# Pre-splitting the last weight chunk of the mixer input projection during the first FFN, with a DRAM store and an SBUF refetch

A Trainium2 kernel in Tile, reviewed for correctness before it was run.

## The reference

~~~python
import math
import jax, jax.numpy as jnp
from jax import lax
import numpy as np
D_MODEL = 2048
BATCH = 1
SEQ = 256
DEPTH = 1
DEC_BATCH = 8
DEC_SEQ = 1
PAST_LEN = 2048
PAGE_SIZE = 128
HEAD_DIM = 64
ATT_WIDTH = D_MODEL // 2
N_Q_HEADS = ATT_WIDTH // HEAD_DIM
N_KV_HEADS = 4
GQA_GROUP = N_Q_HEADS // N_KV_HEADS
KV_WIDTH = N_KV_HEADS * HEAD_DIM
RWKV_WIDTH = D_MODEL - ATT_WIDTH
RWKV_HEADS = RWKV_WIDTH // HEAD_DIM
WINDOW = 128
BLOCK = 128
N_BUCKETS = 32
MAX_DISTANCE = 128
DECAY_LORA = 64
AAA_LORA = 64
GATE_LORA = 128
D_FF = 5504
ATT_COLS = ATT_WIDTH + 2 * KV_WIDTH
SHIFT_COLS = 3 * RWKV_WIDTH + DECAY_LORA + AAA_LORA + GATE_LORA
IN_COLS = ATT_COLS + SHIFT_COLS
RMS_EPS = 1e-5
GN_EPS = 64e-5
FFN_RES = 0.5
kernel_name = "hymba_swa_sink_rwkv7_macaron_step"
def rmsnorm(x, g):
    xf = x.astype(jnp.float32)
    y = xf * lax.rsqrt(jnp.mean(xf * xf, axis=-1, keepdims=True) + RMS_EPS)
    return (y * g.astype(jnp.float32)).astype(x.dtype)
def swiglu(x, wg, wu, wd):
    return (jax.nn.silu(x @ wg) * (x @ wu)) @ wd
def t5_bucket(dist):
    n = jnp.maximum(dist, 0)
    max_exact = N_BUCKETS // 2
    nf = jnp.maximum(n, 1).astype(jnp.float32)
    large = max_exact + (jnp.log(nf / max_exact) / math.log(MAX_DISTANCE / max_exact)
                         * (N_BUCKETS - max_exact)).astype(jnp.int32)
    large = jnp.minimum(large, N_BUCKETS - 1)
    return jnp.where(n < max_exact, n, large)
def sink_attention(q, k, v, dist, valid, rel_bias, sinks):
    bias = rel_bias.astype(jnp.float32)[t5_bucket(dist)]
    bias = jnp.transpose(bias, (2, 0, 1)).reshape(N_KV_HEADS, GQA_GROUP, *dist.shape)
    s = jnp.einsum('...qhgd,...khd->...hgqk', q, k).astype(jnp.float32) * (HEAD_DIM ** -0.5) + bias
    s = jnp.where(valid[..., None, None, :, :], s, -jnp.inf)
    sink = sinks.astype(jnp.float32).reshape(N_KV_HEADS, GQA_GROUP)[:, :, None, None]
    m = jnp.maximum(jnp.max(s, axis=-1, keepdims=True), sink)
    p = jnp.exp(s - m)
    denom = jnp.sum(p, axis=-1, keepdims=True) + jnp.exp(sink - m)
    return jnp.einsum('...hgqk,...khd->...qhgd', (p / denom).astype(v.dtype), v)
def swa_prompt(q, k, v, rel_bias, sinks):
    B, S = q.shape[:2]
    nb = S // BLOCK
    qb = q.reshape(B, nb, BLOCK, N_KV_HEADS, GQA_GROUP, HEAD_DIM)
    pad = ((0, 0), (BLOCK, 0), (0, 0), (0, 0))
    kp = jnp.pad(k, pad).reshape(B, nb + 1, BLOCK, N_KV_HEADS, HEAD_DIM)
    vp = jnp.pad(v, pad).reshape(B, nb + 1, BLOCK, N_KV_HEADS, HEAD_DIM)
    kc = jnp.concatenate([kp[:, :-1], kp[:, 1:]], axis=2)
    vc = jnp.concatenate([vp[:, :-1], vp[:, 1:]], axis=2)
    qi = jnp.arange(BLOCK)[:, None]
    kj = jnp.arange(2 * BLOCK)[None, :]
    dist = BLOCK + qi - kj
    blk = jnp.arange(nb)[:, None, None]
    valid = (dist >= 0) & (dist <= WINDOW) & ((blk > 0) | (kj >= BLOCK))
    o = sink_attention(qb, kc, vc, dist, valid, rel_bias, sinks)
    L = min(WINDOW, S)
    return o.reshape(B, S, ATT_WIDTH), k[:, S - L:], v[:, S - L:]
def swa_decode(q, k, v, k_buf, v_buf, rel_bias, sinks):
    B, T = q.shape[:2]
    L = k_buf.shape[1]
    kc = jnp.concatenate([k_buf.astype(k.dtype), k], axis=1)
    vc = jnp.concatenate([v_buf.astype(v.dtype), v], axis=1)
    qi = jnp.arange(T)[:, None]
    kj = jnp.arange(L + T)[None, :]
    dist = L + qi - kj
    valid = (dist >= 0) & (dist <= WINDOW)
    o = sink_attention(q.reshape(B, T, N_KV_HEADS, GQA_GROUP, HEAD_DIM), kc, vc, dist, valid, rel_bias, sinks)
    return o.reshape(B, T, ATT_WIDTH), kc[:, -L:], vc[:, -L:]
def wkv_scan(S0, r, logw, k, v, kk, a):
    xs = tuple(jnp.swapaxes(t, 0, 1) for t in (r, logw, k, v, kk, a))
    def step(S, inp):
        r_t, lw_t, k_t, v_t, kk_t, a_t = inp
        sa = jnp.einsum('bhij,bhj->bhi', S, -kk_t)
        S = (S * jnp.exp(lw_t)[:, :, None, :] + sa[..., None] * (kk_t * a_t)[:, :, None, :]
             + v_t[..., None] * k_t[:, :, None, :])
        return S, jnp.einsum('bhij,bhj->bhi', S, r_t)
    S, ys = lax.scan(step, S0.astype(jnp.float32), xs)
    return S, jnp.swapaxes(ys, 0, 1)
def rwkv_time_mix(proj, shift0, wkv0, mu, w0, w2, a0, a2, g2, k_k, k_a, r_k, ln_w, ln_b):
    f32 = jnp.float32
    B, T = proj.shape[:2]
    prev = jnp.concatenate([shift0[:, None].astype(proj.dtype), proj[:, :-1]], axis=1)
    xm = (proj + mu * (prev - proj)).astype(f32)
    o1, o2, o3 = RWKV_WIDTH, 2 * RWKV_WIDTH, 3 * RWKV_WIDTH
    o4, o5 = o3 + DECAY_LORA, o3 + DECAY_LORA + AAA_LORA
    r, k, v = xm[..., :o1], xm[..., o1:o2], xm[..., o2:o3]
    wl, al, gl = xm[..., o3:o4], xm[..., o4:o5], xm[..., o5:]
    w = -jax.nn.softplus(-(w0.astype(f32) + jnp.tanh(wl) @ w2.astype(f32))) - 0.5
    logw = -jnp.exp(w)
    a = jax.nn.sigmoid(a0.astype(f32) + al @ a2.astype(f32))
    g = jax.nn.sigmoid(gl) @ g2.astype(f32)
    kk = k * k_k.astype(f32)
    k = k * (1.0 + (a - 1.0) * k_a.astype(f32))
    hs = lambda t: t.reshape(B, T, RWKV_HEADS, HEAD_DIM)
    r, logw, k, v, kk, a = hs(r), hs(logw), hs(k), hs(v), hs(kk), hs(a)
    kk = kk / jnp.maximum(jnp.sqrt(jnp.sum(kk * kk, axis=-1, keepdims=True)), 1e-12)
    S, y = wkv_scan(wkv0, r, logw, k, v, kk, a)
    mean = jnp.mean(y, axis=-1, keepdims=True)
    var = jnp.mean((y - mean) ** 2, axis=-1, keepdims=True)
    yn = ((y - mean) * lax.rsqrt(var + GN_EPS)).reshape(B, T, RWKV_WIDTH) * ln_w.astype(f32) + ln_b.astype(f32)
    bonus = jnp.sum(r * k * r_k.astype(f32), axis=-1, keepdims=True) * v
    out = (yn + bonus.reshape(B, T, RWKV_WIDTH)) * g
    return out, proj[:, -1], S
def trunk_layer(x, attend, shift0, wkv0, lp):
    (n1, f1g, f1u, f1d, nm, w_in, sinks, mu, w0, w2, a0, a2, g2,
     k_k, k_a, r_k, ln_w, ln_b, w_out, n2, f2g, f2u, f2d) = lp
    B, T = x.shape[:2]
    x = x + FFN_RES * swiglu(rmsnorm(x, n1), f1g, f1u, f1d)
    h = rmsnorm(x, nm)
    proj = h @ w_in
    q = proj[..., :ATT_WIDTH].reshape(B, T, N_Q_HEADS, HEAD_DIM)
    k = proj[..., ATT_WIDTH:ATT_WIDTH + KV_WIDTH].reshape(B, T, N_KV_HEADS, HEAD_DIM)
    v = proj[..., ATT_WIDTH + KV_WIDTH:ATT_COLS].reshape(B, T, N_KV_HEADS, HEAD_DIM)
    o_att, k_buf, v_buf = attend(q, k, v, sinks)
    o_rwkv, shift, S = rwkv_time_mix(proj[..., ATT_COLS:], shift0, wkv0, mu, w0, w2, a0, a2, g2,
                                     k_k, k_a, r_k, ln_w, ln_b)
    mixed = jnp.concatenate([o_att, o_rwkv.astype(o_att.dtype)], axis=-1)
    x = x + mixed @ w_out
    x = x + FFN_RES * swiglu(rmsnorm(x, n2), f2g, f2u, f2d)
    return x, k_buf, v_buf, S, shift
def setup_inputs(seed: int = 0) -> dict:
    key = jax.random.key(seed)
    ks = jax.random.split(key, 32)
    f32 = jnp.float32
    nrm = lambda k, shape, s: s * jax.random.normal(k, shape, f32)
    L_win = min(WINDOW, PAST_LEN)
    ramp = (jnp.arange(RWKV_WIDTH, dtype=f32) / (RWKV_WIDTH - 1)) ** 0.85
    return {
        "x_prompt": nrm(ks[0], (BATCH, SEQ, D_MODEL), 1.0),
        "x_sample": nrm(ks[1], (DEC_BATCH, DEC_SEQ, D_MODEL), 1.0),
        "cache_k": nrm(ks[2], (DEPTH, DEC_BATCH, L_win, N_KV_HEADS, HEAD_DIM), 1.0),
        "cache_v": nrm(ks[3], (DEPTH, DEC_BATCH, L_win, N_KV_HEADS, HEAD_DIM), 1.0),
        "state_wkv": nrm(ks[4], (DEPTH, DEC_BATCH, RWKV_HEADS, HEAD_DIM, HEAD_DIM), 0.5),
        "state_shift": nrm(ks[5], (DEPTH, DEC_BATCH, SHIFT_COLS), 1.0),
        "rel_bias": nrm(ks[6], (N_BUCKETS, N_Q_HEADS), 0.5),
        "ffn1_norm": 1.0 + nrm(ks[7], (DEPTH, D_MODEL), 0.02),
        "ffn1_w_gate": nrm(ks[8], (DEPTH, D_MODEL, D_FF), D_MODEL ** -0.5),
        "ffn1_w_up": nrm(ks[9], (DEPTH, D_MODEL, D_FF), D_MODEL ** -0.5),
        "ffn1_w_down": nrm(ks[10], (DEPTH, D_FF, D_MODEL), D_FF ** -0.5),
        "mix_norm": 1.0 + nrm(ks[11], (DEPTH, D_MODEL), 0.02),
        "w_in": nrm(ks[12], (DEPTH, D_MODEL, IN_COLS), D_MODEL ** -0.5),
        "attn_sinks": nrm(ks[13], (DEPTH, N_Q_HEADS), 0.5),
        "shift_mu": jax.random.uniform(ks[14], (DEPTH, SHIFT_COLS), f32),
        "decay_w0": -6.0 + 5.0 * ramp[None, :] + nrm(ks[15], (DEPTH, RWKV_WIDTH), 0.05),
        "decay_w2": nrm(ks[16], (DEPTH, DECAY_LORA, RWKV_WIDTH), 0.1 * DECAY_LORA ** -0.5),
        "aaa_a0": nrm(ks[17], (DEPTH, RWKV_WIDTH), 0.1),
        "aaa_a2": nrm(ks[18], (DEPTH, AAA_LORA, RWKV_WIDTH), AAA_LORA ** -0.5),
        "gate_g2": nrm(ks[19], (DEPTH, GATE_LORA, RWKV_WIDTH), GATE_LORA ** -0.5),
        "key_k": 0.85 + nrm(ks[20], (DEPTH, RWKV_WIDTH), 0.02),
        "key_a": 1.0 + nrm(ks[21], (DEPTH, RWKV_WIDTH), 0.02),
        "bonus_r_k": nrm(ks[22], (DEPTH, RWKV_HEADS, HEAD_DIM), 0.1),
        "ln_x_w": 1.0 + nrm(ks[23], (DEPTH, RWKV_WIDTH), 0.02),
        "ln_x_b": nrm(ks[24], (DEPTH, RWKV_WIDTH), 0.02),
        "w_out": nrm(ks[25], (DEPTH, D_MODEL, D_MODEL), D_MODEL ** -0.5),
        "ffn2_norm": 1.0 + nrm(ks[26], (DEPTH, D_MODEL), 0.02),
        "ffn2_w_gate": nrm(ks[27], (DEPTH, D_MODEL, D_FF), D_MODEL ** -0.5),
        "ffn2_w_up": nrm(ks[28], (DEPTH, D_MODEL, D_FF), D_MODEL ** -0.5),
        "ffn2_w_down": nrm(ks[29], (DEPTH, D_FF, D_MODEL), D_FF ** -0.5),
        "final_norm": 1.0 + nrm(ks[30], (D_MODEL,), 0.02),
    }
def reference(x_prompt, x_sample, cache_k, cache_v, state_wkv, state_shift, rel_bias,
              ffn1_norm, ffn1_w_gate, ffn1_w_up, ffn1_w_down, mix_norm, w_in, attn_sinks,
              shift_mu, decay_w0, decay_w2, aaa_a0, aaa_a2, gate_g2, key_k, key_a, bonus_r_k,
              ln_x_w, ln_x_b, w_out, ffn2_norm, ffn2_w_gate, ffn2_w_up, ffn2_w_down, final_norm):
    xp, xs = x_prompt, x_sample
    B = x_prompt.shape[0]
    kp_l, vp_l, sp_l, shp_l = [], [], [], []
    ks_l, vs_l, ss_l, shs_l = [], [], [], []
    for l in range(DEPTH):
        lp = (ffn1_norm[l], ffn1_w_gate[l], ffn1_w_up[l], ffn1_w_down[l], mix_norm[l], w_in[l],
              attn_sinks[l], shift_mu[l], decay_w0[l], decay_w2[l], aaa_a0[l], aaa_a2[l], gate_g2[l],
              key_k[l], key_a[l], bonus_r_k[l], ln_x_w[l], ln_x_b[l], w_out[l],
              ffn2_norm[l], ffn2_w_gate[l], ffn2_w_up[l], ffn2_w_down[l])
        shift0 = jnp.zeros((B, SHIFT_COLS), x_prompt.dtype)
        wkv0 = jnp.zeros((B, RWKV_HEADS, HEAD_DIM, HEAD_DIM), jnp.float32)
        xp, kp, vp, sp, shp = trunk_layer(
            xp, lambda q, k, v, s: swa_prompt(q, k, v, rel_bias, s), shift0, wkv0, lp)
        xs, kd, vd, sd, shd = trunk_layer(
            xs, lambda q, k, v, s, l=l: swa_decode(q, k, v, cache_k[l], cache_v[l], rel_bias, s),
            state_shift[l], state_wkv[l], lp)
        kp_l.append(kp); vp_l.append(vp); sp_l.append(sp); shp_l.append(shp)
        ks_l.append(kd); vs_l.append(vd); ss_l.append(sd); shs_l.append(shd)
    y_prompt = rmsnorm(xp, final_norm)
    y_sample = rmsnorm(xs, final_norm)
    new_k_prompt = jnp.stack(kp_l, 0)
    new_v_prompt = jnp.stack(vp_l, 0)
    new_wkv_prompt = jnp.stack(sp_l, 0)
    new_shift_prompt = jnp.stack(shp_l, 0)
    new_k_sample = jnp.stack(ks_l, 0)
    new_v_sample = jnp.stack(vs_l, 0)
    new_wkv_sample = jnp.stack(ss_l, 0)
    new_shift_sample = jnp.stack(shs_l, 0)
    return (y_prompt, y_sample, new_k_prompt, new_v_prompt, new_wkv_prompt, new_shift_prompt,
            new_k_sample, new_v_sample, new_wkv_sample, new_shift_sample)
_drawn_inputs = setup_inputs
def setup_inputs(seed=0):
    import zlib
    import numpy as np
    out = dict(_drawn_inputs(seed))
    spreads = {}
    factors = {'ffn1_norm': 4.411,
     'attn_sinks': 199.236,
     'decay_w2': 8.0,
     'key_k': 27.502,
     'ln_x_w': 39.762,
     'ln_x_b': 38.82,
     'ffn2_norm': 7.82,
     'final_norm': 20.67,
     'rel_bias': 24.164,
     'bonus_r_k': 3.372}
    for name, (base, spread) in spreads.items():
        noise = np.random.default_rng([zlib.crc32(name.encode()), seed]).standard_normal(out[name].shape)
        drawn = base * np.exp(spread * noise) if base else spread * noise
        out[name] = __import__('jax').numpy.asarray(drawn.astype(out[name].dtype))
    for name, factor in factors.items():
        out[name] = (out[name] * factor).astype(out[name].dtype)
    return out
~~~

## The kernel before

This version passed the check below.

Parts that the change does not touch are left out, as marked.

~~~python
import math
from contextlib import ExitStack, nullcontext
import numpy as np
import concourse.bass as bass
import concourse.tile as tile
from concourse import mybir
F32 = mybir.dt.float32
F32R = mybir.dt.float32r
AF = mybir.ActivationFunctionType
ALU = mybir.AluOpType
AX = mybir.AxisListType
P = 128
NP = 256
NB = 8
T = NP + NB
D = 2048
KD = 16
FF = 5504
NF = 43
NPAIR = 8
NSH = 26
NIN = 38
HALF = (slice(0, 64), slice(64, 128))
PARTS = [8, 7, 7, 7, 7, 7]
BATCH = [2, 2, 2, 2]
CH, NRAW, NHL = 4, 6, 4
NACC, NM = 3, 5
NH, NQ, NT, NLD = 16, 8, 16, 6
ROW = 320
NWARM = 11
NGM, NKR, NUV, NTT, NBT = 10, 5, 3, 2, 5
LAG = (8, 8, 5, 8)
P1 = (1, 3, 1, 1)
P2 = (2, 4, 1, 1)
TURN = 4
HOP = 3
NSTEP = 3
DWAIT = (11, 13, 13, 7)
PW = (2, 1, 3, 3, 9)
PZ = (2, 4, 2, 4)
PX = (1, 2, 1, 1)
DL = 2
XA = 3
ROWS = ((0, 96), (96, 96), (192, 72))
ALPHA = math.exp(-0.5)
LKV = 26
SEQ = [('b', 0), ('b', 1), ('b', 2), ('kv', 0), ('kv', 1), ('kv', 2), ('kv', 3), ('q', 0), ('q', 1), ('q', 2), ('q', 3), ('b', 3), ('q', 4), ('q', 5), ('q', 6), ('q', 7)]
PASS = [[0, 1, 2, 3], [8, 9, 10, 11, 12, 13, 14, 15], [4, 5, 6, 7]]
VG1, VGM, VG2, VGF = 0, 16, 32, 48
VMU, VKK, VKA, VA0, VRK, VLW, VLB, VSK, VSD = 64, 90, 98, 106, 114, 122, 130, 138, 154
NVEC = 155
CID, CBO, CCM, CMK = 0, 128, 256, 384
def body(tc, I, O):
    nc = tc.nc
    V, A, G, TE, SP = nc.vector, nc.scalar, nc.gpsimd, nc.tensor, nc.sync
    cnt = [0]
    big = [None]
    def uid(s):
        cnt[0] += 1
        return f"{s}{cnt[0]}"
    def tt(e, out, a, b, op):
        return e.tensor_tensor(out=out, in0=a, in1=b, op=op)
    def stt(out, a, s, b, op0, op1):
        return V.scalar_tensor_tensor(out=out, in0=a, scalar=s, in1=b, op0=op0, op1=op1)
    def ts(e, out, a, s1, op0, s2=None, op1=None):
        k = {} if op1 is None else dict(op1=op1)
        e.tensor_scalar(out=out, in0=a, scalar1=s1, scalar2=s2, op0=op0, **k)
    def act(out, in_, f, **k):
        return A.activation(out=out, in_=in_, func=f, **k)
    def bc(ap, shape):
        return ap.broadcast_to(list(shape))
    def mm(out, lhsT, rhs, start=True, stop=True, **k):
        return TE.matmul(out, lhsT, rhs, start=start, stop=stop, **k)
    def behind(i):
        tc.add_manual_dep(i.ins, big[0].ins.name, mybir.DependencyInfo(mybir.DependencyClass.NoSync, mybir.DependencyReason.SCHED_ONLY))
        return i
    tasks = []
    def tick(hold=()):
        for g in list(tasks):
            if g not in hold and next(g, tasks) is tasks:
                tasks.remove(g)
    def drain(only, hold=()):
        while any(g in only for g in tasks):
            tick(hold)
    def spawn(g):
        tasks.append(g)
        return g
    def pause(n):
        for _ in range(n):
            yield
    with ExitStack() as ctx:
        cp = ctx.enter_context(tc.tile_pool(name="cp", bufs=1))
        sp = ctx.enter_context(tc.tile_pool(name="sp", bufs=1))
        wp = ctx.enter_context(tc.tile_pool(name="wp", bufs=1))
        pp = ctx.enter_context(tc.tile_pool(name="pp", bufs=1, space=bass.MemoryType.PSUM))
        dp = ctx.enter_context(tc.tile_pool(name="dp", bufs=1, space=bass.MemoryType.DRAM))
        cur = [None]
        def blk(tag, n, dt=F32):
            t = sp.tile([P, n * ROW + (16 if tag == "e" else 0)], dt, tag=tag, bufs=1, name=uid(tag))
            return [t[:, j * ROW:j * ROW + T] for j in range(n)]
        def pairs(*rows):
            return [(t[j], t[j - 1]) for t in rows for j in range(len(t) - 1, 0, -2)]
        def tmp(shape=(P, T), dt=F32):
            pool, n = cur[0]
            return pool.tile(list(shape), dt, tag="t", bufs=n, name=uid("t"))
        def acc():
            return pp.tile([P, 512], F32, tag="acc", bufs=NACC, name=uid("acc"))
        def mp():
            return pp.tile([P, 512], F32, tag="m", bufs=NM, name=uid("m"))
        def chunk(src, n, e, ahead=True):
            w = n * P
            with tc.high_priority() if ahead else nullcontext():
                raw = wp.tile([P, CH * P], F32, tag="raw", bufs=NRAW, name=uid("raw"))
                hi = wp.tile([P, CH * P], F32R, tag="hi", bufs=NHL, name=uid("hi"))
                lo = wp.tile([P, CH * P], F32R, tag="lo", bufs=NHL, name=uid("lo"))
                SP.dma_start(raw[:, :w], src)
                A.copy(hi[:, :w], raw[:, :w])
                tt(e, lo[:, :w], raw[:, :w], hi[:, :w].bitcast(F32), ALU.subtract)
            return hi, lo
        def gemm(ps, src, xs, step=None, rng=None, ahead=True, ready=None):
            n = len(xs)
            for k0 in range(0, n, CH):
                k1 = min(n, k0 + CH)
                if rng and k0 not in rng:
                    continue
                hi, lo = ready or chunk(src[:, k0 * P:k1 * P], k1 - k0, V, ahead)
                for k in range(k0, k1):
                    xh, xl = xs[k]
                    c = slice((k - k0) * P, (k - k0 + 1) * P)
                    mm(ps[:, :T], hi[:, c], xh, k == 0, False)
                    mm(ps[:, :T], hi[:, c], xl, False, False)
                    big[0] = mm(ps[:, :T], lo[:, c], xh, False, k == n - 1)
                if step:
                    step()
        vec = cp.tile([P, NVEC], F32, name="vec")
        C = cp.tile([P, 512], F32, name="C")
        ss = cp.tile([P, NSH, NB], F32, name="ss")
        ones = cp.tile([P, P], F32, name="ones")
        G.memset(ones, 1.0)
        eps = cp.tile([P, 2], F32, name="eps")
        G.memset(eps[:, 0:1], 1e-5)
        G.memset(eps[:, 1:2], 64e-5)
        act(eps[:, 0:1], eps[:, 0:1], AF.Copy)
        warm = mp()
# ... lines 145 to 148 left out
        class Norm:
            def __init__(self, col, to=None, sq=None, most=2, gains=None):
                self.gains = vec[:, col:col + KD] if gains is None else gains
                self.most, self.xs, self.sums = most, [], [[], []]
                self.to, self.sq, self.free = to, sq, []
            def split(self, x, pin=False):
                k = len(self.xs)
                g = self.gains[:, k:k + 1]
                hi, lo = self.to[k]
                keep = tc.keep_in_program_order if pin else lambda i: i
                ins = keep(act(hi, x, AF.Copy, scale=g))
                keep(stt(lo, x, g, hi.bitcast(F32), ALU.mult, ALU.subtract))
                self.xs.append((hi, lo))
                return ins
            def square(self, x, e=0, pin=False):
                if not (self.sums[0] or self.sums[1] or self.free):
                    self.free = list(self.sq)
                sq = self.free.pop(0)
                keep = tc.keep_in_program_order if pin else lambda i: i
                if e:
                    keep(tt(V, sq, x, x, ALU.mult))
                else:
                    keep(act(sq, x, AF.Square))
                self.sums[e].append(sq)
                if len(self.sums[e]) == self.most:
                    a, b, *c = self.sums[e]
                    keep(tt((G, V)[e], b, b, a, ALU.add))
                    self.sums[e] = [b, *c]
                    self.free.append(a)
            def rstd(self, r):
                ps = mp()
                p = self.sums[0] + self.sums[1]
                for i, q in enumerate(p):
                    mm(ps[:, :T], ones, q, i == 0, i == len(p) - 1)
                act(r, ps[:, :T], AF.Sqrt, scale=1.0 / D, bias=eps[:, 0:1])
                V.reciprocal(r, r)
                return r
        def early(pi):
            keep = tc.keep_in_program_order
            if pi == 1:
# ... lines 189 to 192 left out
        def copy_one():
            n, c, b = copies.pop()
            tc.keep_in_program_order(A.dma_start(O[n][b, 0:127, :], I[c][b, 1:128, :]))
        def hblock(nf):
            h = cur[0][0].tile([P, max(PARTS), 2, ROW], F32R, tag="h", bufs=2, name=uid("h"))
            return [(h[:, k, 1, :T], h[:, k, 0, :T]) for k in reversed(range(nf))]
        def ffn(nrm, xr, gu, dn, nxt, load, begin=None, side=None, ready=None, end=None):
            rstd = None
            f0 = 0
            for pi, nf in enumerate(PARTS):
                hs = hblock(nf)
                late = []
                if begin:
                    early(pi)
                first = pi == 0
                if first:
                    banks = [acc() for _ in range(NACC)] + [mp() for _ in range(NM)]
                    n0 = len(banks) // 2
                    for k in range(len(nrm.xs), CH):
                        at = load(k)
                    for k0 in range(0, KD, CH):
                        if begin and k0 + CH < KD:
                            begin(k0 // CH + 1)
                        xs = nrm.xs + [None] * (KD - len(nrm.xs))
                        for i, ps in enumerate(banks):
                            with tc.issue_after(at.ins) if begin and k0 == 0 < i else nullcontext():
                                gemm(ps, gu[i // 2, i % 2], xs, rng=(k0,), ahead=False, ready=ready)
                            ready = None
                            if i >= len(banks) - CH and k0 + CH < KD:
                                load(k0 + CH + i - len(banks) + CH)
                    for f in range(n0):
                        raw = [tmp(), tmp()]
                        V.tensor_copy(raw[0], banks[2 * f][:, :T])
                        A.copy(raw[1], banks[2 * f + 1][:, :T])
                        late.append((f, *raw))
                for f in range(f0 + n0 if first else f0, f0 + nf):
                    pgu = [acc(), acc()]
                    if first and f == n0:
                        sq = iter(range(KD))
                        def step():
                            for k in [x for _, x in zip(range(2), sq)]:
                                nrm.square(xr[k], k % 2, True)
                    else:
                        step = None
                    if begin and pi and copies:
                        copy_one()
                    if side and pi:
                        next(side, None)
                    for ps, w in zip(pgu, (gu[f, 0], gu[f, 1])):
                        gemm(ps, w, nrm.xs, step)
                    last = f == f0 + nf - 1
                    if rstd is None:
                        rstd = nrm.rstd(tmp())
                    late.append((f, *(x[:, :T] for x in pgu)))
                    now = [late.pop()]
                    for _ in range(len(late) if last else min(len(late), 2 if first and f == n0 + 1 else 1)):
                        now.append(late.pop(0))
                    for j, pg, pu in now:
                        E = V if last else G
# ... lines 252 to 255 left out
                        u = tmp()
                        tt(V, u, pu, rstd, ALU.mult)
                        tt(E, u, u, s, ALU.mult)
                        hi, lo = hs[j - f0]
                        A.copy(hi, u)
                        tt(E, lo, u, hi.bitcast(F32), ALU.subtract)
                if pi == len(PARTS) - 1:
                    nrm.xs = None
                for o in range(KD):
                    ps = acc()
                    gemm(ps, dn[o, :, f0 * P:(f0 + nf) * P], hs)
                    if end and pi == len(PARTS) - 1 and o == KD - 1:
                        end(ps, xr[o])
                        continue
                    stt(xr[o], ps[:, :T], 0.5, xr[o], ALU.mult, ALU.add)
                    if pi == len(PARTS) - 1:
                        nxt(o)
                f0 += nf
        def first_ffn(n2):
            def load(k0):
                return n1.split(xr[k0], True)
            def nxt(o):
                n2.split(xr[o])
                n2.square(xr[o])
                A.dma_start(xsp[o], xr[o])
            with tc.tile_pool(name="f1", bufs=1) as fp:
                cur[0] = (fp, NH)
                x0 = fp.tile([P, KD + T], F32, name="x0")
                A.dma_start(x0, I["x0"])
                n1 = Norm(VG1, pairs(*xs4), ob, gains=x0[:, 0:KD])
                xr = [x0[:, KD:]]
                at = load(0)
                with tc.issue_after(at.ins):
                    first = chunk(I["gu1"][0, 0][:, 0:CH * P], CH, V, False)
                for e, j0, j1 in ((A, 1, 2), (SP, 2, 4)):
                    xg = fp.tile([P, j1 - j0, T], F32, name=uid("x"))
                    e.dma_start(xg, I["xT"][:, j0:j1, :])
                    xr += [xg[:, j] for j in range(j1 - j0)]
                def more(q):
                    xg = fp.tile([P, 4, T], F32, tag="x", bufs=3, name=uid("x"))
                    tc.keep_in_program_order(A.dma_start(xg, I["xT"][:, q * 4:q * 4 + 4, :]))
                    xr.extend(xg[:, j] for j in range(4))
                ffn(n1, xr, I["gu1"], I["dn1"], nxt, load, more, None, first)
        def dec_state(fp, XR):
            n = 4
            keep = tc.keep_in_program_order
            shp = (P, n, 64)
            def bj(i):
                return bc(XR[:, i:i + 1, :], shp)
            for k in range(64 // n):
                r = slice(k * n, k * n + n)
                S, t1, t2 = (fp.tile(list(shp), F32, tag="sd", bufs=9, name=uid("sd")) for _ in range(3))
                SP.dma_start(S, I["st"][:, r, :])
                yield
                keep(tt(V, t1, bc(XR[:, 3, r].unsqueeze(2), shp), bj(4), ALU.mult))
                keep(tt(V, S, S, bj(1), ALU.mult))
                keep(tt(V, t2, bc(XR[:, 0, r].unsqueeze(2), shp), bj(2), ALU.mult))
                keep(tt(V, S, S, t2, ALU.subtract))
                keep(tt(V, S, S, t1, ALU.add))
                yield
                SP.dma_start(O["wkvs"][:, r, :], S)
        def mixing(n2, n3, XD, XR):
            with tc.tile_pool(name="mx", bufs=1) as mx:
                cur[0] = (mx, NT)
                return mixing_body(mx, n2, n3, XD, XR)
        def mixing_body(mx, n2, n3, XD, XR):
            def fix(shape, name):
                return mx.tile(list(shape), F32, name=name)
            def ring(shape, tag, bufs):
                return mx.tile(list(shape), F32, tag=tag, bufs=bufs, name=uid(tag))
            def load(src, shape):
                t = ring(shape, "ld", NLD)
                SP.dma_start(t, src)
                return t
            ident, bo, cm = C[:, CID:CID + P], C[:, CBO:CBO + P], C[:, CCM:CCM + P]
# ... lines 331 to 339 left out
            PJ = [fix((P, 268), f"pj{i}") for i in range(3)]
            for pj in PJ:
                G.memset(pj[:, 0:1], 0.0)
            nmu = fix((P, NSH), "nmu")
            unit = fix((P, 32), "unit")
            for i in range(4):
                G.tensor_copy(unit[i * 32:i * 32 + 32, :], ident[i * 32:i * 32 + 32, i * 32:i * 32 + 32])
            half = fix((P, 16), "half")
            ts(V, half, vec[:, VKA:VKA + 16], 0.5, ALU.mult)
            less = fix((P, 8), "less")
            ts(V, less, half[:, 0:8], -1.0, ALU.mult, 1.0, ALU.add)
            mu = vec[:, VMU:VMU + NSH]
            ts(V, nmu, mu, -1.0, ALU.mult, 1.0, ALU.add)
            tt(V, ss, ss, bc(mu.unsqueeze(2), (P, NSH, NB)), ALU.mult)
            qd = fix((P, 2, NB, 4), "qd")
            nbat = len(BATCH)
            scr = [dp.tile([BATCH[b] * 16, 1024], F32, tag=f"sa{b}", name=f"sa{b}") for b in range(nbat)]
            mixed = [None] * 16
            have = [False]
            def win(t):
                ps = acc()
                gemm(ps, I["win"][t], n2.xs, tick)
                if not have[0]:
                    n2.rstd(rs)
                    have[0] = True
                return ps
            def shifted(t, d):
                ps = win(t)
                pj = PJ[t % 3]
                with tc.high_priority():
                    tt(V, pj[:, 1:1 + T], ps[:, :T], rs, ALU.mult)
                G.tensor_copy(shc[:, t, :], pj[:, NP:NP + NB + 1])
                act(d[:, :NP], pj[:, 0:NP], AF.Copy, scale=vc(VMU + t))
                A.copy(d[:, NP:], ss[:, t, :])
                stt(d, pj[:, 1:1 + T], nmu[:, t:t + 1], d, ALU.mult, ALU.add)
                return d
            la, sgl = fix((P, T), "la"), fix((P, T), "sgl")
            class Batch:
                pass
            def c4(x):
                return x[:, :NP].rearrange("p (c t) -> p c t", c=4)
            def prep(p, bt, k, xrr, xk, xv):
                lw = load(I["lw"][p], (P, 256))
                zp = mp()
                mm(zp[:, :T], lw[0:65, 0:P], tw[0:65, :])
# ... lines 385 to 413 left out
                BK, KR = ring((P, 4, 3, 64), "bk", 2), ring((P, 3, 4, 64), "kr", NKR)
# ... lines 415 to 420 left out
                ts(G, XD[:, 6, p, :], kk[:, NP:T], 0.5, ALU.mult)
                for i, src in ((2, b), (3, xv), (4, kx), (5, xrr)):
                    G.tensor_copy(XD[:, i, p, :], src[:, NP:T])
                dq = rk[:, T:].rearrange("p (s b) -> p s b", s=2)
                tt(G, XD[:, 7, p, :], XD[:, 1, p, :], XD[:, 5, p, :], ALU.mult)
# ... lines 426 to 429 left out
                for e in range(2):
                    for h in range(2):
                        A.copy(bt.UV[HALF[1 - h], e:4:2, k, HALF[h]],
                               vp[HALF[e], :256].rearrange("p (c t) -> p c t", c=2)[:, :, HALF[h]])
                yield from pause(PW[2])
# ... lines 435 to 438 left out
                tt(V, bv, bps[:, :T], xv, ALU.mult)
                A.copy(rk[:, T:], bps[:, T:T + 2 * NB])
                bt.near += 1
                yield from pause(PX[0])
                while bt.near < bt.n:
                    yield
                gps = [mp(), mp()]
# ... lines 446 to 449 left out
                for h in range(2):
                    gm = ring((P, 4, P), "gm", NGM)
                    bt.Gm[k][h] = gm
                    tt(V, gm, gps[h].rearrange("p (c t) -> p c t", c=4), bc(msk.unsqueeze(1), (P, 4, P)), ALU.mult)
                    for blk in range(2):
                        x = blk * 32
                        SP.dma_start(
# ... lines 457 to 472 left out
                BT = ring((P, 4, P), "BT", NBT)
# ... lines 474 to 503 left out
            def chain(bt):
# ... lines 505 to 510 left out
                X = ring((ng * nr, 32, 32), "X", 1)
                Y = ring((ng * nr, nj, 32), "Xt", 1)
# ... lines 513 to 516 left out
                TT = ring((P, n * 4, 64), "TT", NTT)
# ... lines 518 to 529 left out
                YT = X[:, 0:nj, :]
                V.transpose(YT, Y)
                W, PT = ring((P, n, 3, 64), "W", 1), ring((P, n, 3, 64), "PT", 1)
                TN = PT.rearrange("p k c t -> p (k c t)")[:, :n * 128].rearrange("p (m t) -> p m t", t=32)
# ... lines 534 to 562 left out
                N = ring((P, n, 4, 64), "N", 1)
# ... lines 564 to 609 left out
                S = N[:, :, 0, :]
                for c in range(1, 4):
# ... lines 612 to 621 left out
                    S = Sn
# ... lines 623 to 682 left out
            kvn = [None] * 2
            def kvtask(w, p, xs):
                for h in range(2):
                    r = HALF[h]
# ... lines 687 to 717 left out
            def attend(t, q):
# ... lines 719 to 751 left out
                for i, a in ((0, 0), (1, P)):
                    for h in (1, 0):
                        r = HALF[h]
                        hold(mm(op[r, a:NP], Vt[p][:, i, r], pt[h][i], i == 0, i == 1))
                        hold = tc.keep_in_program_order
                A.copy(q[:, :NP], op[:, :NP])
                mixed[8 + t] = q
            sd = fix((P, P), "sd")
            odv = [None]
            qbs = [fix((P, NB, 2, 4), f"qb{p}") for p in range(2)]
            def dec_scores(p):
# ... lines 763 to 768 left out
                for b in range(0, NB, 4):
                    kcs = [load(I["kc"][p, b // 2 + i], (P, 2, P)) for i in range(2)]
                    yield from pause(DL)
                    if b == 0:
                        sps = mp()
                        sv = sps[:, :64].rearrange("p (h x) -> p h x", h=2)
                    for j in range(4):
                        x = (b + j) * 4
                        for r in HALF:
                            mm(sv[r, :, x:x + 4], kcs[j // 2][:, j % 2, r], qb[:, b + j])
                A.copy(sd.rearrange("p (h x) -> p h x", h=2)[:, :, p * 32:p * 32 + 32], sv)
            def dec_attend(att, scores):
                while any(g in tasks for g in scores):
                    yield
                st = sd
# ... lines 784 to 789 left out
                for h in range(2):
                    r = HALF[h]
                    mm(s2[r, P:P + 1], pr[r], ones[r, 0:1])
                bd = load(I["bd"], (P, 129))
                s = tmp((P, 129))
                mxv = ring((P, 4), "mxv", 6)
# ... lines 796 to 803 left out
                pt = sd
                A.copy(pt, tp[:, 0:P])
                pn = mp()
                mm(pn[:, 0:P], ones, dg)
# ... lines 808 to 816 left out
                ov, pv = (x[:, :P].rearrange("p (h x) -> p h x", h=2) for x in (op, pt))
                cvs = [load(I["cv"][b], (P, 256)) for b in range(2)]
                yield
                for b in range(NB):
                    for p in range(2):
                        c0 = p * 32 + b * 4
                        for h in range(2):
                            mm(ov[HALF[h], h, c0:c0 + 4], cvs[0][:, p * P:(p + 1) * P][:, HALF[h]], pv[:, h, c0:c0 + 4])
                    cvs.pop(0)
                    if b + 2 < NB:
                        cvs.append(load(I["cv"][b + 2], (P, 256)))
                    if b % 2:
                        yield
                of = od.rearrange("p a b i -> p (a b i)")
                for h in range(2):
                    r = HALF[h]
                    tt(V, of[r], ov[r, h, :], of[r], ALU.add)
                odv[0] = od
            shifted(0, la)
            act(tw[0:64, :], la[0:64, :], AF.Tanh)
            shifted(1, sgl)
            act(sgl, sgl, AF.Tanh, scale=0.5)
            ts(G, sgl, sgl, 0.5, ALU.mult, 0.5, ALU.add)
            bat, att, bts, scores = [], [], [], []
            for kind, i in SEQ:
                if kind == "b":
                    bt = newbatch(i)
                    for k in range(BATCH[i]):
                        p = bt.p0 + k
                        x = [shifted(2 + 3 * p + j, tmp()) for j in range(3)]
                        spawn(prep(p, bt, k, *x))
                    bat.append(spawn(chain(bt)))
                    bts.append(bt)
                    if len(bat) == len(BATCH):
                        A.dma_start(O["sh"], shc)
                elif kind == "kv":
                    w, p = i // 2, i % 2
                    ps = win(LKV + i)
                    if w:
                        xs = (tmp(),)
                        with tc.high_priority():
                            tt(V, xs[0], ps[:, :T], rs, ALU.mult)
                    else:
                        xs = (kvb[p],)
                        kT[p] = xs[0]
                        with tc.high_priority():
                            tt(V, xs[0], ps[:, :T], rs, ALU.mult)
                    spawn(kvtask(w, p, xs))
                else:
                    ps = win(LKV + 4 + i)
                    q = ob[i]
                    with tc.high_priority():
                        stt(q, ps[:, :T], 0.125, rs, ALU.mult, ALU.mult)
                    att.append(spawn(attend(i, q)))
                    if i % 4 == 3:
                        scores.append(spawn(dec_scores(i // 4)))
                    if len(att) == 8:
                        att.append(spawn(dec_attend(list(att), scores)))
            n2.xs = None
            xr = blk("x1", 8) + blk("x0", 8)
            for o in range(XA):
                SP.dma_start(xr[o], xsp[o])
            def split(i, to):
                hi, lo = to
                n = T if i < 8 else NP
                A.copy(hi[:, :n], mixed[i][:, :n])
                tt((G, V)[i % 2], lo[:, :n], mixed[i][:, :n], hi[:, :n].bitcast(F32), ALU.subtract)
                mixed[i] = (hi, lo)
            def need(ks):
                return [g for i, g in enumerate(bat) if any(k // 2 == i for k in ks)] + (att[:8] if max(ks) > 7 else [])
            k0 = 0
            late = []
            more = blk("e", 2, F32R)
            n3.to = pairs(blk("y", 8, F32R))
            for pi, ks in enumerate(PASS):
                drain(need(ks))
                if ks[0] > 7:
                    late.append(blk("kv", 6, F32R))
                to = pairs(*(late + [xs4[1], more] if ks[0] > 7 else xs4[:1]))
                with tc.high_priority():
                    for k, t in zip(ks, to):
                        split(k, t)
                if ks[0] > 7:
                    drain(att)
                    with tc.high_priority():
                        for k in ks:
                            hi, lo = mixed[k]
                            src = odv[0][:, (k - 8) // 4, :, k % 4]
                            A.copy(hi[:, NP:], src)
                            tt((G, V)[k % 2], lo[:, NP:], src, hi[:, NP:].bitcast(F32), ALU.subtract)
                for o in range(KD):
                    if not pi and o + XA < KD:
                        behind(SP.dma_start(xr[o + XA], xsp[o + XA]))
                    ps = acc()
                    gemm(ps, I["wout"][o, :, k0 * P:(k0 + len(ks)) * P], [mixed[k] for k in ks], tick)
                    with tc.high_priority():
                        tt(V, xr[o], ps[:, :T], xr[o], ALU.add)
                    if pi == len(PASS) - 1 and o < CH:
                        n3.split(xr[o])
                for k in ks:
                    mixed[k] = None
                k0 += len(ks)
            drain(list(tasks))
            n3.to += pairs(blk("o", 8, F32R), *late, xs4[1], more)
            return xr
        def second_ffn(n3, xr, XR):
            fin = Norm(VGF, most=3)
            def load(k):
                if k >= CH:
                    n3.split(xr[k], True)
            with tc.tile_pool(name="f2", bufs=1) as fp:
                cur[0] = (fp, NH)
                ys = [fp.tile([P, 4, T], F32, tag="y", bufs=4, name=uid("y")) for _ in range(4)]
                rt = fp.tile([P, 48], F32, name="rt")
                sq = fp.tile([P, NQ, T], F32, name="sq")
                n3.sq = fin.sq = [sq[:, j] for j in range(NQ)]
                def nxt(o):
                    fin.square(xr[o])
                    if o == 0:
                        act(rt[:, 7:8], fin.sums[0][0][:, 0:1], AF.Sqrt)
                    act(ys[o // 4][:, o % 4], xr[o], AF.Copy, scale=vc(VGF + o))
                def last(ps, x):
                    a, b = slice(0, 176), slice(176, T)
                    q = fin.free.pop(0)
                    u, w = fin.sums[0]
                    tt(G, w, w, u, ALU.add)
# ... lines 943 to 947 left out
                    act(ys[3][:, 3], x, AF.Copy, scale=vc(VGF + KD - 1))
                side = dec_state(fp, XR)
                ffn(n3, xr, I["gu2"], I["dn2"], nxt, load, None, side, end=last)
                assert next(side, side) is side
                p, ident = fin.sums[0], C[:, CID:CID + P]
                assert len(p) == 2
                sm, rp, again = mp(), mp(), acc()
                turn, keep = [mp(), acc(), mp()], tc.keep_in_program_order
                todo = [(j, o) for j in range(3) for o in range(4)]
                def sums(i):
                    for j, (c, n) in enumerate(ROWS):
                        keep(mm(sm[0:n, j:j + 1], p[i][:, c:c + n], ones[:, 0:1], i + j == 0, i == 1, skip_group_check=True))
                def turns(k):
                    for _ in range(k):
                        j, o = todo.pop(0)
                        c, n = ROWS[j]
                        keep(TE.transpose(turn[j][0:n, o * P:o * P + P], ys[2][:, o, c:c + n], ident))
                def spread(to):
                    for j, (c, n) in enumerate(ROWS):
                        keep(TE.transpose(to[:, c:c + n], bc(rt[0:n, j:j + 1], (n, P)), ident[0:n, 0:n]))
                sums(0)
                turns(5)
# ... lines 970 to 973 left out
                yt = fp.tile([P, 3, 512], F32, name="yt")
# ... lines 975 to 977 left out
                spread(rp)
                turns(3)
                ends = [(rt[0:n, j:j + 1], turn[j][0:n, :], yt[0:n, j], O["yt"][c:c + n]) for j, (c, n) in enumerate(ROWS)]
                r, x, y, o = ends[0]
                act(y, x, AF.Copy, scale=r)
                SP.dma_start(o, y)
                r, x, y, o = ends[1]
                ts(V, y, x, r, ALU.mult)
                SP.dma_start(o, y)
                A.copy(rb, again[:, :T])
                r, x, y, o = ends[2]
                act(y, x, AF.Copy, scale=r)
                A.dma_start(o, y)
                for e, q, o, n, r in ((V, SP, 0, 1, rp[:, :T]), (V, A, 1, 3, rp[:, :T]), (G, SP, 4, 4, rb), (V, A, 12, 4, rp[:, :T])):
                    y = ys[o // 4][:, o % 4:o % 4 + n]
                    tt(e, y, y, bc(r.unsqueeze(1), (P, n, T)), ALU.mult)
                    d = min(o, 8)
                    q.dma_start(O["yT"][:, d:d + n, :], y)
        xsp = [dp.tile([P, T], F32, tag=f"xsp{o}", name=f"xsp{o}") for o in range(KD)]
        xs4 = [blk(f"x{i}", 8, F32R) for i in (3, 2, 1, 0)]
        kvb, ob, yb = blk("kv", 6), blk("o", 8), blk("y", 8)
        n2, n3 = Norm(VGM, pairs(*xs4), ob), Norm(VG2)
        first_ffn(n2)
        with tc.tile_pool(name="dx", bufs=1) as dx:
            XD = dx.tile([P, 8, NPAIR, NB], F32, name="XD")
            XR = dx.tile([P, 5, 64], F32, name="XR")
            second_ffn(n3, mixing(n2, n3, XD, XR), XR)
OUTS = dict(yT=(P, 12, T), yt=(T, 512), kp=(2, P, P), vp=(2, P, P), ks=(NB, P, 256), vs=(NB, P, 256),
            wkvp=(NPAIR, P, 64), wkvs=(P, 64, 64), sh=(P, NSH, NB + 1))
def _sources():
    att, o = 1536, []
    t = lambda s: np.arange(s, s + P)
    o += [t(att + 3072), t(att + 3200)]
    for p in range(8):
        o += [t(att + j * 1024 + p * P) for j in range(3)]
    o += [t(1024), t(1152), t(1280), t(1408)]
    for q in range(8):
        o.append(_qcols(q))
    return np.concatenate(o)
def _qcols(t):
# ... lines 1018 to 1023 left out
def layout(i):
# ... lines 1025 to 1027 left out
    for n in (1, 2):
        f = lambda w: w.reshape(KD, P, NF, P).transpose(2, 1, 0, 3).reshape(NF, P, D)
        a[f"gu{n}"] = c(np.stack([f(i[f"ffn{n}_w_gate"][0]), f(i[f"ffn{n}_w_up"][0])], 1))
        a[f"dn{n}"] = c(i[f"ffn{n}_w_down"][0].reshape(NF, P, KD, P).transpose(2, 1, 0, 3).reshape(KD, P, FF))
    a["x0"] = c(np.concatenate([i["ffn1_norm"][0].reshape(KD, P).T, a["xT"][:, 0]], 1))
    cols = _sources()
    a["win"] = c(i["w_in"][0][:, cols].reshape(KD, P, NIN, P).transpose(2, 1, 0, 3).reshape(NIN, P, D))
    rows = np.concatenate([1024 + k * P + np.arange(P) if k < 8 else _qcols(k - 8) for ks in PASS for k in ks])
    a["wout"] = c(i["w_out"][0][rows].reshape(KD, P, KD, P).transpose(2, 1, 0, 3).reshape(KD, P, D))
    v = lambda x: x.reshape(-1, P).T
# ... lines 1038 to 1079 left out
def kernel(**inputs):
# ... lines 1081 to 1084 left out
    I = {k: nc.dram_tensor("in_" + k, v.shape, mybir.dt.from_np(v.dtype), kind="ExternalInput").ap()
         for k, v in arrays.items()}
    O = {k: nc.dram_tensor("out_" + k, s, F32, kind="ExternalOutput").ap() for k, s in OUTS.items()}
    with tile.TileContext(nc, schedule_with_timeline_sim=True) as tc:
        body(tc, I, O)
    r = run_bass_kernel_spmd(nc, [{"in_" + k: v for k, v in arrays.items()}], core_ids=[0])
    return unlay({k: np.asarray(r.results[0]["out_" + k]) for k in OUTS})
~~~

## The change

Each weight chunk of the input projection costs a ScalarE copy and a VectorE subtract to make its hi and lo parts, and the mixing phase is short of both engines. The change makes the parts of the last quarter of projection tiles 3 to 29 in advance, as a side task of the first FFN, and keeps them in a DRAM tile. In the mixing phase each prepared chunk is fetched one tile ahead into alternating halves of the block tagged "o". That block is free between the norm's squares and the attention queries, so no SBUF is added there.

~~~diff
--- before.py
+++ after.py
@@ -43,8 +43,9 @@
 XA = 3
 ROWS = ((0, 96), (96, 96), (192, 72))
 ALPHA = math.exp(-0.5)
 LKV = 26
+AHEAD = range(3, 30)
 SEQ = [('b', 0), ('b', 1), ('b', 2), ('kv', 0), ('kv', 1), ('kv', 2), ('kv', 3), ('q', 0), ('q', 1), ('q', 2), ('q', 3), ('b', 3), ('q', 4), ('q', 5), ('q', 6), ('q', 7)]
 PASS = [[0, 1, 2, 3], [8, 9, 10, 11, 12, 13, 14, 15], [4, 5, 6, 7]]
 VG1, VGM, VG2, VGF = 0, 16, 32, 48
 VMU, VKK, VKA, VA0, VRK, VLW, VLB, VSK, VSD = 64, 90, 98, 106, 114, 122, 130, 138, 154
@@ -116,15 +117,15 @@
                 SP.dma_start(raw[:, :w], src)
                 A.copy(hi[:, :w], raw[:, :w])
                 tt(e, lo[:, :w], raw[:, :w], hi[:, :w].bitcast(F32), ALU.subtract)
             return hi, lo
-        def gemm(ps, src, xs, step=None, rng=None, ahead=True, ready=None):
+        def gemm(ps, src, xs, step=None, rng=None, ahead=True, ready=None, kept=None):
             n = len(xs)
             for k0 in range(0, n, CH):
                 k1 = min(n, k0 + CH)
                 if rng and k0 not in rng:
                     continue
-                hi, lo = ready or chunk(src[:, k0 * P:k1 * P], k1 - k0, V, ahead)
+                hi, lo = kept if kept and k1 == n else ready or chunk(src[:, k0 * P:k1 * P], k1 - k0, V, ahead)
                 for k in range(k0, k1):
                     xh, xl = xs[k]
                     c = slice((k - k0) * P, (k - k0 + 1) * P)
                     mm(ps[:, :T], hi[:, c], xh, k == 0, False)
@@ -270,8 +271,28 @@
                     stt(xr[o], ps[:, :T], 0.5, xr[o], ALU.mult, ALU.add)
                     if pi == len(PARTS) - 1:
                         nxt(o)
                 f0 += nf
+        def split_early(fp):
+            todo = [(I["win"][t][:, 12 * P:], [kept[t - AHEAD[0], :, e] for e in range(2)]) for t in AHEAD]
+            raw, parts = [], []
+            while todo or raw or parts:
+                if parts:
+                    to, both = parts.pop()
+                    for d, x in zip(to, both):
+                        SP.dma_start(d, x.bitcast(F32) if len(d.shape) == 2 else x.bitcast(F32).rearrange("p (k c) -> p k c", k=2))
+                if raw:
+                    to, x = raw.pop()
+                    hi, lo = (fp.tile([P, CH * P], F32R, tag=n, bufs=2, name=uid(n)) for n in ("eh", "el"))
+                    A.copy(hi, x)
+                    tt(V, lo, x, hi.bitcast(F32), ALU.subtract)
+                    parts.append((to, (hi, lo)))
+                if todo:
+                    src, to = todo.pop(0)
+                    x = fp.tile([P, CH * P], F32, tag="er", bufs=2, name=uid("er"))
+                    SP.dma_start(x, src)
+                    raw.append((to, x))
+                yield
         def first_ffn(n2):
             def load(k0):
                 return n1.split(xr[k0], True)
             def nxt(o):
@@ -294,9 +315,11 @@
                 def more(q):
                     xg = fp.tile([P, 4, T], F32, tag="x", bufs=3, name=uid("x"))
                     tc.keep_in_program_order(A.dma_start(xg, I["xT"][:, q * 4:q * 4 + 4, :]))
                     xr.extend(xg[:, j] for j in range(4))
-                ffn(n1, xr, I["gu1"], I["dn1"], nxt, load, more, None, first)
+                side = split_early(fp)
+                ffn(n1, xr, I["gu1"], I["dn1"], nxt, load, more, side, first)
+                assert next(side, side) is side
         def dec_state(fp, XR):
             n = 4
             keep = tc.keep_in_program_order
             shp = (P, n, 64)
@@ -355,11 +378,22 @@
             nbat = len(BATCH)
             scr = [dp.tile([BATCH[b] * 16, 1024], F32, tag=f"sa{b}", name=f"sa{b}") for b in range(nbat)]
             mixed = [None] * 16
             have = [False]
+            early = {}
+            def fetch(t):
+                if t not in AHEAD:
+                    return
+                if not early:
+                    early[None] = sp.tile([P, 8 * ROW], F32, tag="o", bufs=1, name=uid("o"))
+                x = early[None][:, t % 2 * 8 * P:(t % 2 + 1) * 8 * P]
+                with tc.high_priority():
+                    SP.dma_start(x.rearrange("p (e c) -> p e c", e=2), kept[t - AHEAD[0]])
+                early[t] = [x[:, e * CH * P:(e + 1) * CH * P].bitcast(F32R) for e in range(2)]
             def win(t):
                 ps = acc()
-                gemm(ps, I["win"][t], n2.xs, tick)
+                fetch(t + 1)
+                gemm(ps, I["win"][t], n2.xs, tick, kept=early.get(t))
                 if not have[0]:
                     n2.rstd(rs)
                     have[0] = True
                 return ps
@@ -837,8 +871,9 @@
             shifted(1, sgl)
             act(sgl, sgl, AF.Tanh, scale=0.5)
             ts(G, sgl, sgl, 0.5, ALU.mult, 0.5, ALU.add)
             bat, att, bts, scores = [], [], [], []
+            ob = None
             for kind, i in SEQ:
                 if kind == "b":
                     bt = newbatch(i)
                     for k in range(BATCH[i]):
@@ -863,8 +898,9 @@
                             tt(V, xs[0], ps[:, :T], rs, ALU.mult)
                     spawn(kvtask(w, p, xs))
                 else:
                     ps = win(LKV + 4 + i)
+                    ob = ob or blk("o", 8)
                     q = ob[i]
                     with tc.high_priority():
                         stt(q, ps[:, :T], 0.125, rs, ALU.mult, ALU.mult)
                     att.append(spawn(attend(i, q)))
@@ -992,8 +1028,9 @@
                     y = ys[o // 4][:, o % 4:o % 4 + n]
                     tt(e, y, y, bc(r.unsqueeze(1), (P, n, T)), ALU.mult)
                     d = min(o, 8)
                     q.dma_start(O["yT"][:, d:d + n, :], y)
+        kept = dp.tile([len(AHEAD), P, 2, CH * P], F32, tag="kept", name="kept")
         xsp = [dp.tile([P, T], F32, tag=f"xsp{o}", name=f"xsp{o}") for o in range(KD)]
         xs4 = [blk(f"x{i}", 8, F32R) for i in (3, 2, 1, 0)]
         kvb, ob, yb = blk("kv", 6), blk("o", 8), blk("y", 8)
         n2, n3 = Norm(VGM, pairs(*xs4), ob), Norm(VG2)
~~~

## The check

The check is the build for the chip, then a run in the instruction-level simulator with its race detector on. The run must end, and the outputs must be finite and agree with the reference within bounds. The ways it can end:

A. it passes
B. a data race: two accesses to the same memory (SBUF, PSUM or DRAM) that nothing orders, a PSUM bank conflict among them
C. a semaphore race: a wait that different increments can meet, or an increment or clear that is not ordered with a wait and can change what the wait sees
D. deadlock or hang: instructions wait on each other for ever, whether the build finds the cycle, the simulator stops, or the run times out
E. NaN or inf turns up in an output or on the way
F. wrong values: finite, but they differ from the reference by more than the check allows
G. a read of memory that was never written or still holds another tile's data, or an access out of bounds
H. the build refuses the kernel: no space, an operand or instruction that the hardware rules do not allow, or a check of the builder such as low-precision accumulation
I. the chip stops the program with an error

## The review, before the run

**Side task.** `todo` holds 27 tiles. The three-stage loop yields 29 times and ends on the 30th call. `if side and pi` gives 5 × 7 = 35 calls, so `assert next(side, side) is side` holds. `er`, `eh` and `el` have two slots each, and at most one entry waits in `raw` and in `parts`. The added 12 KiB per partition in pool `f1` brings the estimate to about 190 kB, which fits.

**Layout of `kept`.** The write `kept[t - AHEAD[0], :, e]` is `[P, 512]`. The read `kept[t - AHEAD[0]]` is `[P, 2, 512]`, and the halves end at column 2048 of 2560. `k1 == n` selects only the chunk at `k0 = 12`, matching `[:, 12 * P:]`. Tile orders the DRAM write and read. Both DMA sides are F32, so neither casts.

**Names.** `early` and `ob` become locals of `mixing_body`, and `kept` is a parameter of `gemm`. No visible line is broken by the shadowing.

**First handover of "o".** The old `ob` holds the squares of `n2`, last read by `n2.rstd(rs)` in `win(0)`. The first real fetch is `fetch(3)` in `win(2)`, which comes later. This is safe.

**Order of the projection tiles.** This is the doubtful place. `fetch(t + 1)` and `t % 2` assume that `t` rises by one through all of `AHEAD`. `SEQ` does not do that. With `shifted(2 + 3 * p + j)` and `LKV = 26`, the order is:
- 0 to 19 (LoRA tiles, b0, b1, b2)
- 26 to 29 (kv)
- 30 to 33 (q0 to q3)
- 20 to 25 (b3)
- 34 to 37

The consequences are:
- `win(19)` runs `fetch(20)` into half 0.
- `win(26)` finds nothing in `early` and takes the ordinary chunk, which is harmless.
- `win(27)` runs `fetch(28)` into half 0, over the data for tile 20 that has not been used.
- After `win(30)`, `ob = ob or blk("o", 8)` makes a new tile on tag "o", which has `bufs=1`.
- Later `win(20)` takes `early.get(20)`, and `fetch(21)` to `fetch(26)` write `early[None]`. These are accesses to the older "o" tile after its successor was requested and written in program order.

**Slots.** The older tile is released only after all its accessors, which now include the matmuls of `win(20)` to `win(25)`. The first write of the new tile is q0's `stt(q, ps[:, :T], 0.125, rs, ...)`. It must wait for that release.

That `stt` is also the reader that frees the PSUM bank of `win(30)`. The `stt`s of q1 to q3 write the same new tile, so they wait too. Tag "acc" has `NACC = 3` banks, and `win(30)`, `win(31)` and `win(32)` take all three. `win(33)` gets no bank, and `win(20)` comes after it in the order of that tag.

The cycle is:
1. The q0 `stt` waits for the release of the fetch tile.
2. The release waits for the matmuls of `win(20)` to `win(25)`.
3. Those matmuls wait for an "acc" bank.
4. The bank waits for the q0 `stt`.

No reordering breaks this, and `high_priority` does not help. The scheduler should find it when the context closes, before code generation or simulation.

If the slots did not block, `win(20)` would multiply its last quarter by the weights of tile 28. That would corrupt pair 6 of the RWKV part, so wrong values are the next candidate. A refusal of access to the superseded tile is another.

**Other checks.** The F32 tile viewed as F32R holds bits that the split already rounded. A builder rule on the producer's dtype is a small risk, and code generation would come after the scheduling failure. Within 3 to 19 the two halves alternate correctly, and Tile tracks the write after read.

The place that deserves the least trust is the lifetime of `early[None]` across q0 to q3 and batch 3.

Chances: A 3, B 1, C 1, D 82, E 1, F 5, G 4, H 3, I 0.

Forecast: D

## The result

The version deadlocked.

~~~text
DeadlockException: Deadlock detected!
Tile x12973_15858 (needed by I-15860, InstDMACopy from kernel.py::914) is waiting for a slot of tag 'x1' of pool 'sp' (bufs=1); all of that tag's slots are held by x14_109.
Tile TT2954_15775 (needed by I-15776, InstMemset from kernel.py::553) is waiting for a slot of tag 'TT' of pool 'mx' (bufs=2); all of that tag's slots are held by TT2385_12603, TT2557_13614.
Tile ld2695_14325 (needed by I-14326, InstDMACopy from kernel.py::351) is waiting for a slot of tag 'ld' of pool 'mx' (bufs=6); all of that tag's slots are held by ld2584_13781, ld2585_13783, ld2610_13910, ld2611_13912, ld2647_14081, ld2648_14083.
Tile o2578_13740 (needed by I-13741, InstTensorScalarPtr from kernel.py::65) is waiting for a slot of tag 'o' of pool 'sp' (bufs=1); all of that tag's slots are held by o2060_10818.
Tile acc2640_14052 (needed by I-14059, InstMatmult from kernel.py::74) is waiting for a slot of tag 'acc' of pool 'pp' (bufs=3); all of that tag's slots are held by acc2564_13656, acc2579_13742, acc2605_13871.
Tile hi2687_14280 (needed by I-14283, InstTensorCopy from kernel.py::118) is waiting for a slot of tag 'hi' of pool 'wp' (bufs=4); all of that tag's slots are held by hi2642_14054, hi2650_14086, hi2666_14144, hi2672_14171.
Tile raw2756_14628 (needed by I-14631, InstDMACopy from kernel.py::117) is waiting for a slot of tag 'raw' of pool 'wp' (bufs=6); all of that tag's slots are held by raw2686_14279, raw2697_14329, raw2717_14406, raw2740_14513, raw2746_14544, raw2749_14571.
Tile PT2744_14533 (needed by I-14534, InstTensorTensor from kernel.py::63) is waiting for a slot of tag 'PT' of pool 'mx' (bufs=1); all of that tag's slots are held by PT2547_13518.
If the tiles on a line above must be live at the same time, raise bufs= for their tag or give some of them another tag.
  line 1125, in kernel: with tile.TileContext(nc, schedule_with_timeline_sim=True) as tc:
~~~

## The repair

A later version passed the same check. Against the failing version:

~~~diff
--- before.py
+++ after.py
@@ -38,19 +38,19 @@
 DWAIT = (11, 13, 13, 7)
 PW = (2, 1, 3, 3, 9)
 PZ = (2, 4, 2, 4)
 PX = (1, 2, 1, 1)
 DL = 2
 XA = 3
 ROWS = ((0, 96), (96, 96), (192, 72))
 ALPHA = math.exp(-0.5)
 LKV = 26
-AHEAD = range(3, 30)
+AHEAD = [*range(3, 20), *range(26, 30)]
 SEQ = [('b', 0), ('b', 1), ('b', 2), ('kv', 0), ('kv', 1), ('kv', 2), ('kv', 3), ('q', 0), ('q', 1), ('q', 2), ('q', 3), ('b', 3), ('q', 4), ('q', 5), ('q', 6), ('q', 7)]
 PASS = [[0, 1, 2, 3], [8, 9, 10, 11, 12, 13, 14, 15], [4, 5, 6, 7]]
 VG1, VGM, VG2, VGF = 0, 16, 32, 48
 VMU, VKK, VKA, VA0, VRK, VLW, VLB, VSK, VSD = 64, 90, 98, 106, 114, 122, 130, 138, 154
 NVEC = 155
 CID, CBO, CCM, CMK = 0, 128, 256, 384
 def body(tc, I, O):
     nc = tc.nc
     V, A, G, TE, SP = nc.vector, nc.scalar, nc.gpsimd, nc.tensor, nc.sync
@@ -267,19 +267,19 @@
                     gemm(ps, dn[o, :, f0 * P:(f0 + nf) * P], hs)
                     if end and pi == len(PARTS) - 1 and o == KD - 1:
                         end(ps, xr[o])
                         continue
                     stt(xr[o], ps[:, :T], 0.5, xr[o], ALU.mult, ALU.add)
                     if pi == len(PARTS) - 1:
                         nxt(o)
                 f0 += nf
         def split_early(fp):
-            todo = [(I["win"][t][:, 12 * P:], [kept[t - AHEAD[0], :, e] for e in range(2)]) for t in AHEAD]
+            todo = [(I["win"][t][:, 12 * P:], [kept[i, :, e] for e in range(2)]) for i, t in enumerate(AHEAD)]
             raw, parts = [], []
             while todo or raw or parts:
                 if parts:
                     to, both = parts.pop()
                     for d, x in zip(to, both):
                         SP.dma_start(d, x.bitcast(F32) if len(d.shape) == 2 else x.bitcast(F32).rearrange("p (k c) -> p k c", k=2))
                 if raw:
                     to, x = raw.pop()
                     hi, lo = (fp.tile([P, CH * P], F32R, tag=n, bufs=2, name=uid(n)) for n in ("eh", "el"))
@@ -374,30 +374,31 @@
             mu = vec[:, VMU:VMU + NSH]
             ts(V, nmu, mu, -1.0, ALU.mult, 1.0, ALU.add)
             tt(V, ss, ss, bc(mu.unsqueeze(2), (P, NSH, NB)), ALU.mult)
             qd = fix((P, 2, NB, 4), "qd")
             nbat = len(BATCH)
             scr = [dp.tile([BATCH[b] * 16, 1024], F32, tag=f"sa{b}", name=f"sa{b}") for b in range(nbat)]
             mixed = [None] * 16
             have = [False]
             early = {}
-            def fetch(t):
-                if t not in AHEAD:
+            def fetch(i):
+                if i >= len(AHEAD):
                     return
                 if not early:
                     early[None] = sp.tile([P, 8 * ROW], F32, tag="o", bufs=1, name=uid("o"))
-                x = early[None][:, t % 2 * 8 * P:(t % 2 + 1) * 8 * P]
+                x = early[None][:, i % 2 * 8 * P:(i % 2 + 1) * 8 * P]
                 with tc.high_priority():
-                    SP.dma_start(x.rearrange("p (e c) -> p e c", e=2), kept[t - AHEAD[0]])
-                early[t] = [x[:, e * CH * P:(e + 1) * CH * P].bitcast(F32R) for e in range(2)]
+                    SP.dma_start(x.rearrange("p (e c) -> p e c", e=2), kept[i])
+                early[AHEAD[i]] = [x[:, e * CH * P:(e + 1) * CH * P].bitcast(F32R) for e in range(2)]
             def win(t):
                 ps = acc()
-                fetch(t + 1)
+                if t + 1 == AHEAD[0] or t in AHEAD:
+                    fetch(AHEAD.index(t) + 1 if t in AHEAD else 0)
                 gemm(ps, I["win"][t], n2.xs, tick, kept=early.get(t))
                 if not have[0]:
                     n2.rstd(rs)
                     have[0] = True
                 return ps
             def shifted(t, d):
                 ps = win(t)
                 pj = PJ[t % 3]
                 with tc.high_priority():
~~~

## Which parts matter

Each of these was run through the same check:

- only the part of the repair at lines 47 to 47 (from `AHEAD = range(3, 30)`) of the failing version: was refused by the build ("IndexError: index 23 for dimension 0 is out of range [0, 21) for [21, 128, 2, 512]. Note bass does not support negative indexing. /   line 1037, in body: first_ffn(n2) /   line 320, in first_ffn: ffn(n1, xr, I["gu1"], I["dn1"], nxt, load, more, side, first)")
- only the part of the repair at lines 276 to 276 (from `todo = [(I["win"][t][:, 12 * P:], [kept[t - AHEAD[0], :, e] for e in r`) of the failing version: deadlocked, as before
- only the part of the repair at lines 388 to 394 (from `x = early[None][:, t % 2 * 8 * P:(t % 2 + 1) * 8 * P]`) of the failing version: passed the check

## Why

**The fault.** `AHEAD = range(3, 30)` and `fetch(t + 1)` treat the projection tiles as if they were used in numeric order. `SEQ` sets another order. With `shifted(2 + 3 * p + j)`, `LKV = 26` and `win(LKV + 4 + i)`, the calls run 0 to 19, then 26 to 29 (kv), 30 to 33 (q0 to q3), 20 to 25 (b3), and 34 to 37. Tiles 20 to 25 lie in `AHEAD` but come after q0.

**Holder and waiter, in code order.**
1. `early[None]` is requested in `fetch(3)`, called from `win(2)`. It takes the only slot of tag "o" (`bufs=1`).
2. After `win(30)`, `ob = ob or blk("o", 8)` requests the next tile of that tag (called the second below, and the fetch tile the first; the tile with the squares of `n2` came before both). Its first writer is q0's `stt(q, ps[:, :T], 0.125, rs, ...)`.
3. Later in the code, `win(20)` to `win(25)` still use the first tile. `early.get(t)` gives their matmuls its halves, and `fetch(21)` to `fetch(26)` write it.

The second tile waits for the release of the first, and that release waits for all accessors, including those matmuls. The same q0 `stt` is also the reader that frees the bank of `win(30)`. The `stt`s of q1 and q2 write the same new tile, so they wait as well. With `NACC = 3`, the banks of `win(30)`, `win(31)` and `win(32)` stay taken. `win(33)` gets none, and `win(20)` stands behind it in tag "acc".

**The message.** It shows both waits. Tile `o2578_13740`, needed by an `InstTensorScalarPtr` at line 65 (the `stt` helper), waits on `o2060_10818`. Tile `acc2640_14052` waits while `acc2564_13656`, `acc2579_13742` and `acc2605_13871` hold the tag. The creation numbers fit: one "acc" tile before `o2578`, then two after it, then the waiter. The "hi", "raw" and "x1" waits fit work queued behind this. The "TT", "PT" and "ld" waits run partly through lines left out and are not settled.

**The repair.** `AHEAD = [*range(3, 20), *range(26, 30)]` takes tiles 20 to 25 out. Together with the new condition in `win` (under the old `fetch(t + 1)`, `win(25)` would still call `fetch(26)`), the last access to the fetch tile is in `win(29)`, before the second tile is requested. This removes the cycle itself and does not merely silence it.

Run alone, that line is refused by the build. `kept` now has 21 entries, and `kept[t - AHEAD[0], :, e]` in `split_early` gives 26 − 3 = 23. So `enumerate` at line 276 and `kept[i]` in `fetch` must go with it. Line 276 alone changes nothing, since over a range `i` equals `t - 3`; it deadlocked as before. The remaining index changes fetch the next tile in list order, so that 19 hands over to 26 in alternating halves.

**The third run** needs care. Counting lines, 388 to 394 do not include `def fetch(t):` or `if t not in AHEAD:`. In that splice `i` inside `fetch` is therefore the variable of `mixing_body`, which is the `SEQ` index during the calls that get past the guard. Only `early[3]` to `early[6]` are ever set, each after its tile has been used. No `early.get(t)` finds anything, and every chunk is split the ordinary way. `win(20)` to `win(25)` still issue DMAs into the old tile, but those need no "acc" bank. The pass thus fits the account that the matmul reads close the cycle. It leaves the prefetch without use, so it is no cure of the feature.

**A second fault, hidden behind the first.** `fetch(28)` in `win(27)` writes half 0, where `fetch(20)` put data not yet used. `win(20)` would take tile 28's weights. No run reached this (not run). The full repair removes it too.

## On a chip

The deadlock is found when the kernel is built, so no program reaches the chip. By the code alone, a build that got past it (not run) would still give wrong values there, since the fetch for tile 28 overwrites the unused parts of tile 20.

## The review in hindsight

The forecast was right, and so was the cause. The deciding step was to write out the order of the `win` calls from `SEQ` rather than trust the tile numbers, and then to ask which accesses to `early[None]` come after `ob = ob or blk("o", 8)`. The review then joined two resources: the `stt` that waits for the "o" slot is also the reader that frees an "acc" bank, and `NACC = 3` runs out before `win(20)`. The message names the same "o" wait and three held "acc" tiles whose numbers fit `win(30)` to `win(32)`, and it is raised when the `TileContext` closes, as forecast.

It also found the overwrite of tile 20 by tile 28 and rightly ranked it behind the deadlock.

One weak spot is the SBUF figure of "about 190 kB", for which no arithmetic is given. The added 12 KiB does follow from six 2 KiB slots. Nothing in the result depended on the total.

## What to carry to other kernels

When a prefetch borrows a one-slot tag from a later tile, list the real order of its uses from the schedule table, not from the index numbers. Look for any use that comes, in code order, after the successor tile's first write: that write then has to wait for it. If that write also frees a PSUM bank that the late uses need, the waits close into a cycle. A pass of a partial fix does not show that the feature still works: check that the prepared data is actually looked up.
